# A change to a kernel

A Trainium2 kernel in raw Bass. Each change is traced through the code before it is run; then its result is given, and at the end why.

## The inputs

From the reference program:

~~~python
D_MODEL = 1024
BATCH = 1
SEQ = 128
DEPTH = 2
DEC_BATCH = 1
DEC_SEQ = 512
PAST_LEN = 128
GRID_W = 64
N_MIXERS = 2
N_ATTN_LAYERS = (DEPTH + 1) // 2
N_SSM_LAYERS = DEPTH // 2
N_HEADS = 16
N_KV_HEADS = 4
HEAD_DIM = 64
Q_WIDTH = N_HEADS * HEAD_DIM
KV_WIDTH = N_KV_HEADS * HEAD_DIM
WINDOW = 128
BLOCK = 128
ROPE_BASE = 10000.0
SSM_WIDTH = D_MODEL
SSM_GROUP = 16
N_GROUPS = SSM_WIDTH // SSM_GROUP
STATE = 64
SSM_CHUNK = 128
D_FF = -(-8 * D_MODEL // (3 * 256)) * 256
DN_ALPHA = (2 * DEPTH) ** 0.25
DN_BETA = (8 * DEPTH) ** -0.25
LN_EPS = 1e-5
NEG_INF = -1e30
kernel_name = "hybrid_swa_s5_diffusion_step"
~~~

The reference program's inputs, by name, type and shape:

~~~text
x_prompt: float32 [1, 128, 1024]
x_sample: float32 [1, 512, 1024]
cache_k: float32 [1, 1, 128, 4, 64]
cache_v: float32 [1, 1, 128, 4, 64]
state_ssm_re: float32 [1, 1, 2, 64, 64]
state_ssm_im: float32 [1, 1, 2, 64, 64]
c: float32 [1, 1024]
c_ctx: float32 [1024]
w_ada: float32 [2, 1024, 6144]
b_ada: float32 [2, 6144]
ln_g: float32 [2, 2, 1024]
ln_b: float32 [2, 2, 1024]
w_qkv: float32 [1, 1024, 1536]
w_o: float32 [1, 1024, 1024]
attn_sink: float32 [1, 16]
ssm_w_in: float32 [1, 1024, 1024]
ssm_lam_re: float32 [1, 2, 64, 64]
ssm_lam_im: float32 [1, 2, 64, 64]
ssm_log_dt: float32 [1, 2, 64]
ssm_b_re: float32 [1, 2, 64, 64, 16]
ssm_b_im: float32 [1, 2, 64, 64, 16]
ssm_c_re: float32 [1, 2, 64, 16, 64]
ssm_c_im: float32 [1, 2, 64, 16, 64]
ssm_d: float32 [1, 1024]
ssm_w_glu: float32 [1, 1024, 2048]
ssm_w_out: float32 [1, 1024, 1024]
ffn_w1: float32 [2, 1024, 2816]
ffn_w3: float32 [2, 1024, 2816]
ffn_w2: float32 [2, 2816, 1024]
~~~

## The kernel

This version passes the check below. Parts that the changes do not touch are left out, as marked.

~~~python
from contextlib import ExitStack, nullcontext
import numpy as np
import concourse.bass as bass
from concourse import mybir
ACT = mybir.ActivationFunctionType
ALU = mybir.AluOpType
F32 = mybir.dt.float32
F32R = mybir.dt.float32r
P = 128
D = 1024
KT = D // P
CTX = 128
LAT = 512
TOK = CTX + LAT
HALF = TOK // 2
FF = 2816
HEADS = 16
KV_HEADS = 4
HD = 64
GROUPS = 64
GCH = 16
STATE = 64
CHUNK = 8
NCHUNK = TOK // CHUNK
CCH = CTX // CHUNK
LCH = LAT // CHUNK
ALPHA = 4.0 ** 0.25
LN_EPS = 1e-5
SCALE = HD ** -0.5
NEG = -1e30
# ... lines 31 to 36 left out
for _ph, (_f0, _n) in enumerate(PHASES):
    STAGES += [(f"up0{_ph}", 2 * _n), (f"down0{_ph}", 8)]
STAGES += [("win", 8), ("glu", 16), ("wout", 8)]
for _ph, (_f0, _n) in enumerate(PHASES):
    STAGES += [(f"up1{_ph}", 2 * _n), (f"down1{_ph}", 8)]
BASE, COUNT = {}, {}
_at = 0
for _name, _n in STAGES:
    BASE[_name], COUNT[_name] = _at, _n
    _at += _n
PANELS = _at
ADA = 2 * MODQ
ADA_FIRST, ADA_SECOND = 2 * KT, MODQ + 2 * KT
ADA_SECOND_AT, ADA_THIRD_AT = BASE["wo"] + SLOTS, BASE["glu"] + SLOTS
def ada_before(name):
    return ADA_FIRST if name == "qkv" else ADA_SECOND if BASE[name] < BASE["glu"] else ADA
PAIRS_BEFORE, _at = {}, 0
for _name, _n in STAGES:
    PAIRS_BEFORE[_name] = _at
    if _name.startswith("up") or _name == "glu":
# ... lines 57 to 69 stand in the diff
    ang = np.stack([(t // 64).astype(np.float32)[:, None] * inv, (t % 64).astype(np.float32)[:, None] * inv])
    rope = np.zeros((2, P, LAT), np.float32)
    for p in range(P):
        axis, half, f = (p % HD) // 32, (p % 32) // 16, p % 16
        rope[0, p] = np.cos(ang[axis, :, f])
        rope[1, p] = np.sin(ang[axis, :, f]) * (1.0 if half else -1.0)
    return {"k_ident": ident, "k_masks": masks, "k_rope": rope}
class Chain:
    def __init__(self, eng, sem):
        self.eng, self.sem, self.n, self.i, self.per = eng, sem, 0, None, 0
    def value(self):
        return self.n if self.i is None else self.n + self.i * self.per
    def link(self, ins):
        self.n += 1
        ins.then_inc(self.sem, 1)
# ... lines 85 to 90 left out
def hybrid_step(nc, I, O):
    ctx = ExitStack()
    with ctx:
        def psum(name, shape):
            return ctx.enter_context(nc.psum_tensor(name, shape, F32))
        def sem(name):
            return ctx.enter_context(nc.semaphore(name))
        top = [((nc.sbuf_base + 63) // 64) * 64]
        def place(name, shape, dt=F32, at=None):
            size = int(np.prod(shape[1:])) * 4
            size = (size + 31) // 32 * 32
            where = top[0] if at is None else at
            t = nc.alloc_sbuf_tensor_at(name, shape, dt, offset=where)
            if at is None:
                top[0] += size
            return t, where + size
        def sb(name, shape, dt=F32):
            return place(name, shape, dt)[0]
        X = sb("X", [P, KT, TOK])
# ... lines 110 to 122 left out
        XH = sb("XH", [P, KT, TOK], F32R)
        XL = sb("XL", [P, KT, TOK], F32R)
        AR, AI = sb("AR", [P, 2, GROUPS]), sb("AI", [P, 2, GROUPS])
        H0, FINS = sb("H0", [P, 2, GROUPS]), sb("FINS", [P, 2, GROUPS])
        common_end = top[0]
        HH, e = place("HH", [P, KT, TOK], F32R, at=common_end)
        HL, e = place("HL", [P, KT, TOK], F32R, at=e)
        GT, e = place("GT", [P, 2, TOK], at=e)
        HT, ffn_end = place("HT", [P, 2, TOK], at=e)
        ACC, _e = place("ACC", [P, TOK], at=nc.sbuf_usable_end // 32 * 32 - 4 * TOK)
        SQ, e = place("SQ", [P, 2, TOK], at=common_end)
        YT, e = place("YT", [P, 2, TOK], at=e)
        XM, e = place("XM", [P, 2, TOK], at=e)
        RSTD, e = place("RSTD", [P, TOK], at=e)
        RT, e = place("RT", [P, TOK], at=e)
        STD, ln_end = place("STD", [P, TOK], at=e)
# ... lines 139 to 152 stand in the diff
        CV, e = place("CV", [P, 2 * P], at=e)
        SINK, e = place("SINK", [P, HEADS], at=e)
        STAT, e = place("STAT", [P, 8, 8], at=e)
        xh_at = common_end - 4 * 512 - 2 * KT * TOK * 4
        G, e = place("G", [P, 2, 2, 8, 9, GCH], at=xh_at)
        BTS, e = place("BTS", [P, 2, 8, 2, P], at=e)
        BBS, e = place("BBS", [P, 2, 2, 8, GCH], at=e)
        assert e <= common_end - 4 * 512
        Q1, e = place("Q1", [P, 8, 6, GCH], at=e)
        assert e <= common_end - 4 * 512
        acc_at = nc.sbuf_usable_end // 32 * 32 - 4 * TOK
        early = acc_at - 4 * (4 * GROUPS * GCH) - 4 * (4 * STATE + 8 * P + 12 * STATE + 8 + D)
        assert early >= ffn_end
        LAM, e = place("LAM", [GROUPS, 2, 2, STATE], at=early)
        ZR, e = place("ZR", [GROUPS, P], at=e)
# ... lines 168 to 197 left out
        ST, st_end = place("ST", [P, TOK // CHUNK + 2, 2, GROUPS], at=common_end + 4 * KT * TOK)
        UT, _e = place("UT", [P, KT, TOK], at=common_end + 4 * KT * TOK)
        YC, e = place("YC", [NCHUNK, 2, CHUNK, P], at=common_end + 4 * KT * TOK)
        YIN, e = place("YIN", [P, KT, TOK], at=e)
# ... lines 202 to 213 left out
        U_SCR = nc.dram_tensor("u_scratch", (D, TOK), F32, kind="Internal").ap()
        OUTN, _e = place("OUTN", [P, 2, D], at=common_end)
        assert e <= nc.sbuf_usable_end, (e, nc.sbuf_usable_end)
        PS = psum("PS", [P, 8, 512])
        PSF = PS[:, :, :].rearrange("p b n -> p (b n)")
        def halves(bank):
            return PS[:, bank:bank + 2, 0:HALF]
# ... lines 221 to 236 left out
        attn_in = sem("attn_in")
# ... lines 238 to 245 left out
        mt_in = sem("mt_in")
        mods_ps = sem("mods_ps")
        mods_read = sem("mods_read")
        ada_done = sem("ada_done")
        x_t = sem("x_t")
        x_ready = sem("x_ready")
        xm_ready = sem("xm_ready")
        xh_ready = sem("xh_ready")
        xl_ready = sem("xl_ready")
        ln_sum, ln_mean, ln_cent = sem("ln_sum"), sem("ln_mean"), sem("ln_cent")
        ln_sq, ln_sqsum, ln_std = sem("ln_sq"), sem("ln_sqsum"), sem("ln_std")
        ln_y, ln_x = sem("ln_y"), sem("ln_x")
        out_t, out_a, out_v = sem("out_t"), sem("out_a"), sem("out_v")
        out_dma = [sem(f"out_dma{u}") for u in range(2)]
        kv_out = sem("kv_out")
# ... lines 261 to 267 stand in the diff
             "in", "a", "v", "t", "g", "kern_ps", "ks_copied", "ks", "bp", "bpv", "bt_ps", "bt",
             "inc_ps", "inc_a", "inc_v", "scan_t", "scan", "ent_a", "ent_v", "y_ps", "y", "yt_ps",
             "fin_ps", "fin", "fin_out", "gelu", "gelu_hi", "gelu_lo")]
        cp_out, bt_out, ks_out = [[sem(f"s5_{x}_out{u}") for u in range(2)] for x in ("cp", "bt", "ks")]
        u_out, u_in = [[sem(f"s5_u_{x}{half}") for half in range(2)] for x in ("out", "in")]
        bt_in = [sem(f"s5_bt_in{u}") for u in range(2)]
        cp_in = [sem(f"s5_cp_in{u}") for u in range(2)]
        pchain = Chain(nc.gpsimd, pool_chain)
        def loop(eng, trips):
            return eng.Fori(0, trips) if trips > 1 else nullcontext(0)
        def panel_parts(name, i, u):
            full = RAW[:, u, :, :]
            if name == "qkv":
                w = I["w_qkv"][0].rearrange("(k p) n -> p k n", p=P)
                if isinstance(i, int) and i == 2:
                    return [(full, w[:, :, D + P * u:D + P * u + P])]
                return [(RAW[:, u, :, HD * h:HD * h + HD], w[:, :, bass.ds(512 * i + 256 * h + HD * u, HD)])
                        for h in range(2)]
            if name == "wo":
                w = I["w_o"][0].rearrange("(b h j d) n -> b h d j n", b=2, h=2, j=4)
                return [(RAW[HD * h:HD * h + HD, u, 4 * b:4 * b + 4, :], w[b, h][:, :, bass.ds(512 * i + P * u, P)])
                        for b in range(2) for h in range(2)]
            if name.startswith("up"):
                layer, ph = int(name[2]), int(name[3])
                w = I["ffn_w1" if u % 2 == 0 else "ffn_w3"][layer].rearrange("(k p) n -> p k n", p=P)
                return [(full, w[:, :, bass.ds(PHASES[ph][0] * P + 256 * i + P * (u // 2), P)])]
            if name.startswith("down"):
                layer, ph = int(name[4]), int(name[5])
                f0, n = PHASES[ph]
                w = I["ffn_w2"][layer].rearrange("(k p) n -> p k n", p=P)
                return [(RAW[:, u, 0:n, :], w[:, f0:f0 + n, bass.ds(512 * i + P * u, P)])]
            if name == "glu":
                w = I["ssm_w_glu"][0].rearrange("(k p) (v c n) -> p k v c n", p=P, v=2, n=P)
                src = w[:, :, 1 - u % 2, bass.ds(2 * i + u // 2, 1), :]
                return [(full, src.rearrange("p k a n -> p k (a n)"))]
            w = I["ssm_w_in" if name == "win" else "ssm_w_out"][0].rearrange("(k p) n -> p k n", p=P)
            return [(full, w[:, :, bass.ds(512 * i + P * u, P)])]
        def load_turn(sp, name, i, first=False, after_ada=0):
            for u in range(SLOTS):
# ... lines 307 to 309 left out
                elif not first:
# ... lines 311 to 318 left out
        def load_ada(sp, first, count, dense=None):
            layer, col = divmod(first, MODQ)
            w = I["w_ada"][layer].rearrange("(u k p) n -> u p k n", p=P, u=SLOTS)
            def body(i, peeled=False):
                for u in range(SLOTS):
                    if not peeled:
                        sp.wait_ge(ada_done, first + SLOTS * i + u - SLOTS + 1)
# ... lines 326 to 331 left out
            if dense is None:
# ... lines 333 to 338 left out
        def split_hi(n, u, ada, first=False):
            nc.scalar.wait_ge(raw_in[u], (n - u) * 16 + 64 + ada * 16)
            if not first:
                nc.scalar.wait_ge(pe_done, n - SLOTS + 1)
            nc.scalar.activation(WH[:, u], RAW[:, u], ACT.Copy).then_inc(hi_ready, 1)
        def split_lo(n, u):
            nc.vector.wait_ge(hi_ready, n + 1)
            nc.vector.tensor_tensor(WL[:, u], RAW[:, u], WH[:, u].bitcast(F32), ALU.subtract).then_inc(lo_ready, 1)
# ... lines 347 to 355 left out
        def pe_stage(pe, name, moving_h, moving_l, kt=KT, ready=None, count=0):
            base = BASE[name]
            def tile(u, k):
                for w, m, start, stop in ((WH, moving_h, k == 0, False), (WH, moving_l, False, False),
                                          (WL, moving_h, False, k == kt - 1)):
# ... lines 361 to 371 left out
            for k in range(kt):
                pe.wait_ge(ready, count + k + 1)
                for u in range(SLOTS):
                    ins = tile(u, k)
                    if k == kt - 1:
                        ins.then_inc(pe_done, 1)
            with loop(pe, COUNT[name] // SLOTS - 1) as i:
                for u in range(SLOTS):
                    split_panel(base + SLOTS * (i + 1) + u)
                    for k in range(kt):
                        ins = tile(u, k)
                    ins.then_inc(pe_done, 1)
        def pe_ada(pe, group, bank):
# ... lines 385 to 388 left out
            for k in range(2):
                for u in range(SLOTS):
                    if k == 0:
                        pe.wait_ge(raw_in[u], 64 * (group + 1) + 16 * before)
                    ins = nc.tensor.matmul(PS[QUAD * u:QUAD * u + QUAD, bank, :], SC[:, 2 * u + k, :],
# ... lines 394 to 397 left out
        ADA_PARTS = [(0, 0, 2, 3, 0), (0, 2, 6, 7, 0), (1, 0, 2, 7, P), (1, 2, 6, 7, 0)]
        GROUPS_IN = [4, 12, 16, 24]
        def act_rows(group, bank):
# ... lines 401 to 406 left out
            a.activation(ROWS[:, :], PS[:, bank, :], ACT.Copy).then_inc(rows_read, 1)
        def pool_ada(part):
            g = nc.gpsimd
            layer, first, end, bank, c0 = ADA_PARTS[part]
# ... lines 411 to 418 left out
            n = (end - first) * KT
            for s in range(2):
                for u in range(SLOTS):
                    row = (2 * u + s) * n
                    g.dma_start(MT[row % P:row % P + n, part % 2, row // P], M_SCR[layer, s, u].rearrange("(q p) -> q p", p=P)
                                [first * KT:end * KT, :]).then_inc(mt_in, 16)
# ... lines 425 to 437 left out
        def pe_mods(pe, part):
            layer, first, end, bank, c0 = ADA_PARTS[part]
            n = 2 * (end - first) * KT
# ... lines 441 to 443 left out
            for half, c in folds:
                ins = nc.tensor.matmul(PS[:, bank, c0:c0 + n], MT[:, part % 2, half, :], IDENT[:, c:c + n],
                                       start=((half, c) == folds[0]), stop=((half, c) == folds[-1]))
            ins.then_inc(mods_ps, 1)
        def pe_ffn(pe, layer, r):
            for ph, (_first, n) in enumerate(PHASES):
                up, down = f"up{layer}{ph}", f"down{layer}{ph}"
                pe_stage(pe, up, XH, XL, ready=xl_ready, count=r * KT)
# ... lines 452 to 465 left out
        v_link = vchain.link
        def act_gated(name, func):
            base = BASE[name]
            def body(i, last):
                for c in range(2):
# ... lines 471 to 477 left out
                    nc.scalar.activation(HH[:, bass.ds(2 * i + c, 1), :].rearrange("p a t -> p (a t)"),
                                         HT[:, c, :], ACT.Copy).then_inc(hid_hi, 1)
            stage_loop(nc.scalar, name, body)
        def dve_gated(name, pairs_before):
            base = BASE[name]
            def body(i, last):
                for c in range(2):
                    n = base + SLOTS * i + 2 * c
                    pair = pairs_before + 2 * i + c
                    nc.vector.wait_ge(silu_done, pair + 1)
                    nc.vector.wait_ge(pe_done, n + 2)
                    if pairs_before:
                        nc.vector.wait_ge(hid_lo, pair - 1)
# ... lines 491 to 495 left out
                    nc.vector.wait_ge(hid_hi, pair + 1)
                    one = bass.ds(2 * i + c, 1)
                    nc.vector.tensor_tensor(HL[:, one, :].rearrange("p a t -> p (a t)"), HT[:, c, :],
                                            HH[:, one, :].rearrange("p a t -> p (a t)").bitcast(F32),
                                            ALU.subtract).then_inc(hid_lo, 1)
# ... lines 501 to 508 left out
        def stream_parts(permuted):
            if not permuted:
                return [(0, 0, slice(0, CTX), slice(0, CTX)), (1, 0, slice(CTX, HALF), slice(CTX, HALF)),
                        (1, 1, slice(0, HALF), slice(HALF, TOK))]
            return [(s, h, cs, h) for h in range(2) for s, cs in ((0, slice(0, CCH)), (1, slice(CCH, NCHUNK)))]
        norm_after = [BASE["wo"] + 8, BASE["down02"] + 8, BASE["wout"] + 8, BASE["down12"] + 8]
        def dve_residual(name, layer, gate):
# ... lines 516 to 522 left out
            def body(i, last):
                for u in range(SLOTS):
# ... lines 525 to 528 left out
                    for s, b, cols, where in stream_parts(layer == 1):
                        if layer == 0:
                            src, dst = PS[:, 2 * u + b, cols], tile[:, where]
# ... lines 532 to 537 left out
                    if sums:
                        k = SLOTS * i + u
                        if k:
                            v_link(add_to_sum(k - 1))
# ... lines 542 to 562 left out
        def dve_mods(part):
            v = nc.vector
            layer, first, end, bank, c0 = ADA_PARTS[part]
            q = slice(first * KT, end * KT)
            n = (end - first) * KT
            if part:
                v.wait_ge(mods_ps, max(part, 2))
                src = PS[:, bank, c0:c0 + 2 * n].rearrange("p (s q) -> p q s", s=2)
# ... lines 571 to 577 left out
            for sixth in range(first, end):
                cols = MODS[:, layer, sixth * KT:(sixth + 1) * KT, :]
                if sixth % 3 == 1:
                    v_link(v.tensor_scalar(cols, cols, 1.0, None, ALU.add))
                if sixth % 3 == 2:
                    v_link(v.tensor_scalar(cols, cols, 1.0 / ALPHA, None, ALU.mult))
        def perm_view(tile):
            return tile.rearrange("p (t c) -> p t c", c=NCHUNK)
        def dve_norm(q):
            v = nc.vector
            v.wait_ge(ln_mean, q + 1)
            for k in range(KT):
                v.tensor_tensor(by_half(X[:, k, :]), by_half(X[:, k, :]), halves(0), ALU.subtract).then_inc(ln_cent, 1)
            v.wait_ge(ln_std, 2 * q + 2)
            v_link(v.tensor_tensor(RT[:, :], RSTD[:, :], RSTD[:, :], ALU.mult))
            v_link(v.scalar_tensor_tensor(out=by_half(RT[:, :]), in0=halves(2), scalar=LN_EPS / ALPHA ** 2,
                                          in1=by_half(RT[:, :]), op0=ALU.add, op1=ALU.mult))
            v_link(v.tensor_scalar(RT[:, :], RT[:, :], -0.5, 1.5, ALU.mult, ALU.add))
            v_link(v.tensor_tensor(RSTD[:, :], RSTD[:, :], RT[:, :], ALU.mult))
# ... lines 597 to 623 left out
        def dve_modulate(r, layer, shift, before):
            v = nc.vector
            def low(k):
                v.wait_ge(xh_ready, KT * r + k + 1)
                v.tensor_tensor(XL[:, k, :], XM[:, k % 2, :], XH[:, k, :].bitcast(F32), ALU.subtract).then_inc(xl_ready, 1)
            for k in range(KT):
# ... lines 630 to 634 left out
                for s in range(2):
                    if r < 2:
                        cols = slice(0, CTX) if s == 0 else slice(CTX, TOK)
                        src, dst = X[:, k, cols], XM[:, k % 2, cols]
                    else:
                        cols = slice(0, CCH) if s == 0 else slice(CCH, NCHUNK)
# ... lines 641 to 647 left out
        def act_high(r, k):
            a = nc.scalar
            a.wait_ge(xm_ready, KT * r + k + 1)
            a.activation(XH[:, k, :], XM[:, k % 2, :], ACT.Copy).then_inc(xh_ready, 1)
        def dve_norm_modulate(q, r, layer, shift):
            dve_norm(q)
            def before(k):
                if k == 0:
                    dve_norm_scale(q, 0)
                if k < KT - 1:
                    dve_norm_scale(q, k + 1)
                nc.vector.wait_ge(ln_x, KT * q + k + 1)
            dve_modulate(r, layer, shift, before)
        def act_norm_modulate(q, r):
            act_norm(q)
            act_norm_shift(q, 0)
            for k in range(KT):
                if k < KT - 1:
# ... lines 666 to 676 stand in the diff
            t = lambda bank, col, src: nc.tensor.transpose(PS[:, bank, P * col:P * col + P], src, IDENT[:, :])
            for bank in range(2):
                for b in range(2):
                    for d in range(2):
                        c0 = CTX + P * (2 * bank + b)
                        ins = t(bank, 2 * b + d, QKVT[:, 10 + d, c0:c0 + P])
                ins.then_inc(att_t, 1)
            for d in range(2):
                t(2, d, QKVT[:, 10 + d, 0:CTX])
                ins = t(2, 2 + d, QKVT[:, 8 + d, 0:CTX])
            ins.then_inc(att_t, 1)
            for d in range(2):
                ins = t(3, d, CK[:, P * d:P * d + P])
            ins.then_inc(att_t, 1)
        def act_attention_start():
# ... lines 692 to 698 stand in the diff
            a.activation(KN[:, :], PS[:, 2, 2 * P:4 * P], ACT.Copy).then_inc(att_kv, 1)
            a.wait_ge(att_t, 4)
            a.activation(KCT[:, :, :].rearrange("p b d -> p (b d)"), PS[:, 3, 0:2 * P], ACT.Copy).then_inc(att_kv, 1)
        SWAP_HALVES = [(p + 16) % 32 for p in range(32)]
        def dve_rotate(out, src, cos, sin, swap):
            v = nc.vector
            v_link(v.stream_shuffle(swap, src, SWAP_HALVES))
            v_link(v.tensor_tensor(swap, swap, sin, ALU.mult))
            v_link(v.tensor_tensor(out, src, cos, ALU.mult))
            return v.tensor_tensor(out, out, swap, ALU.add)
        def dve_attention_start():
            v = nc.vector
            v.wait_ge(psum_free, qkv_end)
            v.wait_ge(attn_in, 16 * ATTN_DMAS)
# ... lines 713 to 732 stand in the diff
            sin = ROPE[:, 1, tok].unsqueeze(1).to_broadcast([P, 4, P])
            if turn >= 4:
                v.wait_ge(att_s, 8 * (turn - 2) + 8)
# ... lines 736 to 758 stand in the diff
            v_link(v.reciprocal(STAT[:, 7, c:c + 4], STAT[:, 6, c:c + 4]))
            for j in range(4):
# ... lines 761 to 786 stand in the diff
            for j in range(4):
                a.activation(S[:, c + j, 0:width], S[:, c + j, 0:width], ACT.Exp, bias=STAT[:, 2, c + j:c + j + 1],
                             scale=SCALE, accum_out=STAT[:, 4, c + j:c + j + 1]).then_inc(att_exp, 1)
# ... lines 790 to 829 stand in the diff
                for j in range(4):
                    pe.wait_ge(att_p, 4 * t + j + 1)
                    if 4 * t + j >= 2:
                        pe.wait_ge(att_pt, 4 * t + j - 1)
                    for k in range(kt):
                        ins = nc.tensor.transpose(PS[:, 4 + j % 2, P * k:P * k + P],
                                                  S[:, 4 * (t % 2) + j, P * k:P * k + P], IDENT[:, :])
                    ins.then_inc(att_tr, 1)
# ... lines 838 to 850 stand in the diff
        def complex_mult(eng, chn, out_re, out_im, ar, ai, br, bi, t1, t2, minus_bi=None):
            chn.link(eng.tensor_tensor(t1, ar, br, ALU.mult))
            chn.link(eng.tensor_tensor(t2, ai, bi, ALU.mult))
            chn.link(eng.tensor_tensor(out_re, t1, t2, ALU.subtract))
            chn.link(eng.tensor_tensor(t1, ar, bi if minus_bi is None else minus_bi, ALU.mult))
            chn.link(eng.tensor_tensor(t2, ai, br, ALU.mult))
            return eng.tensor_tensor(out_im, t1, t2, ALU.add if minus_bi is None else ALU.subtract)
        def pool_ssm_start(g):
            g.wait_ge(att_ol, len(STEPS))
            by_group = lambda a: a.rearrange("d g p -> g d p")
            g.dma_start(LAM[:, 0], by_group(I["ssm_lam_re"][0])).then_inc(ssm_in, 16)
            g.dma_start(LAM[:, 1], by_group(I["ssm_lam_im"][0])).then_inc(ssm_in, 16)
            g.dma_start(GM[:, 4], by_group(I["state_ssm_re"][0, 0])).then_inc(ssm_in, 16)
            g.dma_start(GM[:, 5], by_group(I["state_ssm_im"][0, 0])).then_inc(ssm_in, 16)
            for d in range(2):
                g.dma_start(LDT[:, d:d + 1], I["ssm_log_dt"][0, d].rearrange("(g a) -> g a", a=1)).then_inc(ssm_in, 16)
            for r, nm in enumerate(("re", "im")):
                for d in range(2):
                    rows = slice(STATE * d, STATE * d + STATE)
                    g.dma_start(BN[rows, r], I["ssm_b_" + nm][0, d].rearrange("g p m -> p g m")).then_inc(ssm_in, 16)
                    g.dma_start(CN[:, r, :, d, :], I["ssm_c_" + nm][0, d].rearrange("g n p -> (g n) p")
                                 .rearrange("(T q) p -> q T p", q=P)).then_inc(ssm_in, 16)
            g.dma_start(DB[:, :], I["ssm_d"][0:1, :].to_broadcast([GCH, D])).then_inc(ssm_in, 16)
# ... lines 874 to 884 left out
        def act_ssm_start():
            a = nc.scalar
            a.wait_ge(ssm_t, 1)
            a.activation(AC[:, :, :], PS[:, 0, 0:6 * GROUPS].rearrange("p (a g) -> p a g", g=GROUPS), ACT.Copy).then_inc(ssm_a, 1)
            for n in range(4):
                a.wait_ge(ssm_t, 2 + n)
                a.activation(CT[:, n // 2, 4 * (n % 2):4 * (n % 2) + 4, :].rearrange("p a n -> p (a n)"),
                             PS[:, 4 + n, :], ACT.Copy).then_inc(ssm_a, 1)
            a.wait_ge(ssm_v, 4)
            a.activation(POWB[0:64], POW[0:64, :, 0:8, :][:, :, ::-1, :], ACT.Copy).then_inc(ssm_a, 1)
            a.activation(POWB[64:P], POW[64:P, :, 0:8, :], ACT.Copy).then_inc(ssm_a, 1)
            a.activation(POWC[0:64, 0:2], POW[0:64], ACT.Copy).then_inc(ssm_a, 1)
            a.activation(POWC[0:64, 2], POW[0:64, 1], ACT.Copy, scale=-1.0).then_inc(ssm_a, 1)
            a.activation(POWC[64:P, 0:2], POW[64:P][:, :, ::-1, :], ACT.Copy).then_inc(ssm_a, 1)
            a.activation(POWC[64:P, 2], POW[64:P, 1][:, ::-1, :], ACT.Copy, scale=-1.0).then_inc(ssm_a, 1)
        def dve_discretise():
# ... lines 901 to 909 left out
            chn.link(ts(T1[:, :], ZI[:, :], 1.0 / (2 * np.pi), None, ALU.mult))
# ... lines 911 to 933 left out
            chn.link(tt(gm(3), gm(3), T3[:, :], ALU.subtract))
# ... lines 935 to 986 left out
        def dve_kernels(T, slot):
# ... lines 988 to 990 left out
            v_link(v.tensor_tensor(mid, mid, KM[:, slot], ALU.add))
            v.tensor_tensor(mid, mid, DI[:, bass.ds(8 * T, 8), :], ALU.add).then_inc(ks_ready, 1)
        def dve_prep(i, slot, first):
# ... lines 994 to 999 left out
            if not first:
# ... lines 1001 to 1005 left out
            if not first:
                v.wait_ge(bt_ps, 4 * T - 4)
            v.wait_ge(g_ready, 2 * T + 2)
            complex_mult(v, vchain, *inputs_powers(T, slot, slice(POOL_GROUPS, 8), w(W1, 8, 2), w(W2, 8, 2))).then_inc(bpv_ready, 1)
            v.wait_ge(bpv_ready, T + 1)
            if not first or slot:
                dve_kernels(T - 1, 1 - slot)
        def pool_prep(T):
# ... lines 1014 to 1017 left out
            complex_mult(g, pchain, *inputs_powers(T, T % 2, slice(0, POOL_GROUPS), Q1[:, :, :, :], Q2[:, :, :, :])).then_inc(bp_ready, 1)
# ... lines 1019 to 1022 left out
        def act_prep(i, slot, first):
# ... lines 1024 to 1026 left out
            for d in range(2):
                rows = slice(64 * d, 64 * d + 64)
                a.dma_start(C_SCR[bass.ds(T, 1)][:, rows].rearrange("a p (g n) -> p (a g) n", n=P),
                            G[rows, slot, :, :, 1 - d:9 - d, :].rearrange("p r g k n -> p (r g) (k n)")).then_inc(cp_out[slot], 16)
            a.wait_ge(kern_ps, 16 * T + 16)
            if not first:
                a.wait_ge(ks_out[slot], 16 * i)
            bwd, fwd = [PS[0:GCH, b:b + 2, :].rearrange("m b (g n) -> m (b g) n", n=P) for b in (4, 6)]
            a.activation(KS[:, slot, :, 0:7 * GCH], bwd[:, :, 0:7 * GCH], ACT.Copy).then_inc(ks_copied, 1)
            a.activation(KS[:, slot, :, 7 * GCH:15 * GCH], fwd, ACT.Copy).then_inc(ks_copied, 1)
            a.activation(KM[:, slot], bwd[:, :, 7 * GCH:P], ACT.Copy).then_inc(ks_copied, 1)
            if not first:
                a.wait_ge(bt_out[slot], 16 * i)
            for n in range(4):
                a.wait_ge(bt_ps, 4 * T + n + 1)
                a.activation(BTS[:, slot, 2 * n:2 * n + 2, :, :].rearrange("p g r n -> p (g r n)"), PS[:, n, :], ACT.Copy).then_inc(bt_ready, 1)
# ... lines 1043 to 1045 left out
            if not first or slot:
                store_kernels(T - 1, 1 - slot)
        def pe_prep(i, slot, first):
# ... lines 1049 to 1051 left out
            if not first or slot:
                pe.wait_ge(ks_copied, 3 * T)
            for g in range(8):
                for d in range(2):
                    rows = FWD if d else BWD
                    for r in range(2):
                        c0 = P * (g % 4)
                        ins = nc.tensor.matmul(PS[0:GCH, 4 + 2 * d + g // 4, c0:c0 + P], BBS[rows, slot, r, g, :],
                                               G[rows, slot, r, g, 1 - d:9 - d, :].rearrange("p k n -> p (k n)"),
# ... lines 1061 to 1064 left out
            if not first or slot:
# ... lines 1066 to 1071 left out
        def over_batches(eng, body, chn=None, per=0):
            for slot in range(2):
                body(0, slot, True)
            with eng.Fori(1, NB // 2) as i:
                if chn is not None:
# ... lines 1077 to 1079 left out
                if chn is not None:
                    chn.leave(NB // 2 - 1)
        def scan_views():
            return [(FWD, slice(0, CCH), slice(1, 1 + CCH)), (FWD, slice(CCH, NCHUNK), slice(CCH + 2, CCH + 2 + LCH)),
                    (BWD, slice(0, CCH), slice(CCH, 0, -1)), (BWD, slice(CCH, NCHUNK), slice(CCH + 1 + LCH, CCH + 1, -1))]
        def entering_views():
            return [(FWD, slice(0, CCH), slice(0, CCH)), (FWD, slice(CCH, NCHUNK), slice(CCH + 1, CCH + 1 + LCH)),
                    (BWD, slice(0, CCH), slice(CCH - 1, None, -1)), (BWD, slice(CCH, NCHUNK), slice(CCH + LCH, CCH, -1))]
        def load_u8(eng, half):
            eng.wait_ge(u_out[half], 16 * 4)
            gs = slice(32 * half, 32 * half + 32)
# ... lines 1091 to 1093 left out
        def pool_ssm(g):
# ... lines 1095 to 1109 left out
            for r, nm in enumerate(("new_re", "new_im")):
# ... lines 1111 to 1120 left out
        def pe_ssm(pe):
            pe.wait_ge(psum_free, BASE["win"] + KT)
            for T in range(NB):
# ... lines 1124 to 1128 left out
                for g in range(8):
                    for r in range(2):
                        c0 = 256 * (g % 2) + P * r
                        ins = nc.tensor.matmul(PS[:, 4 * (T % 2) + g // 2, c0:c0 + NCHUNK], BT[:, T % 2, g, r, :],
# ... lines 1133 to 1166 left out
        def scan_inputs(engine, T, parts, done):
            engine.wait_ge(inc_ps, T + 1)
            for rows, chunks, slots in parts:
                src = PS[rows, 4 * (T % 2):4 * (T % 2) + 4, :].rearrange("p b (g r c) -> p (b g) r c", g=2, r=2)[:, :, :, chunks]
                dst = ST[rows, slots, :, 8 * T:8 * T + 8].rearrange("p c r g -> p g r c")
                if engine is nc.scalar:
                    ins = engine.activation(dst, src, ACT.Copy)
# ... lines 1174 to 1176 left out
        def entering(engine, T, parts, done):
            for rows, chunks, slots in parts:
                src = ST[rows, slots, :, 8 * T:8 * T + 8].rearrange("p c r g -> p r g c")
                dst = ENT[rows, :, 8 * T:8 * T + 8, chunks]
                if engine is nc.scalar:
                    ins = engine.activation(dst, src, ACT.Copy)
# ... lines 1183 to 1185 left out
        def act_ssm():
# ... lines 1187 to 1197 left out
            for T in range(NB + 1):
                if T < NB:
# ... lines 1200 to 1202 left out
                    a.activation(YC[:, T % 2].rearrange("c t (g n) -> c g t n", n=GCH),
                                 PSF[0:NCHUNK, 1024 * (T % 2):1024 * (T % 2) + 1024].rearrange("c (g t n) -> c g t n", g=8, n=GCH),
                                 ACT.Copy).then_inc(y_ready, 1)
# ... lines 1206 to 1209 left out
            a.activation(FIN[:, :, :].rearrange("g r n -> g (r n)"), PS[0:GROUPS, 0, 0:2 * P], ACT.Copy).then_inc(fin_ready, 1)
            a.wait_ge(y_ps, NB)
            for m in range(KT):
                a.wait_ge(gelu_done, m + 1)
                a.activation(XH[:, m, :], YIN[:, m, :], ACT.Copy).then_inc(gelu_hi, 1)
        def dve_ssm():
# ... lines 1216 to 1218 left out
            v_link(v.memset(ST[:, 0, :, :], 0.0))
            v_link(v.tensor_copy(ST[:, CCH + 1, :, :], H0[:, :, :]))
# ... lines 1221 to 1225 left out
            def run(trips, first, n, count0):
                with loop(v, trips) as i:
                    for u in range(UN):
                        c = count0 + 4 * UN * i + 4 * u
                        s = first + UN * i + u
# ... lines 1231 to 1254 left out
            for m in range(KT):
                v.wait_ge(gelu_hi, m + 1)
                v.tensor_tensor(XL[:, m, :], YIN[:, m, :], XH[:, m, :].bitcast(F32), ALU.subtract).then_inc(gelu_lo, 1)
        def XBANK(k):
            return 4 + 2 * (k % 2)
        def act_out(a):
            for b in range(5):
# ... lines 1262 to 1264 left out
                a.activation(OUTN[:, b % 2, 0:512], PS[:, 2 * (b % 4), :], ACT.Copy).then_inc(out_a, 1)
# ... lines 1266 to 1282 left out
        block = ctx.enter_context(nc.Block())
        @block.sync
        def _(sp):
            rows = [(0, 0, I["b_ada"].rearrange("l (q p) -> (l q) p", p=P)),
                    (0, 96, I["ln_g"].rearrange("l i (k p) -> (l i k) p", p=P)),
                    (1, 0, I["ln_b"].rearrange("l i (k p) -> (l i k) p", p=P)),
                    (1, 32, I["c_ctx"].rearrange("(k p) -> k p", p=P)),
                    (1, 40, I["c"].rearrange("b (k p) -> (b k) p", p=P)),
                    (1, 48, I["ssm_d"].rearrange("b (k p) -> (b k) p", p=P))]
            for t, r, src in rows:
                sp.dma_start(SV[r:r + src.shape[0], t, :], src).then_inc(small_in, 16)
            sp.dma_start(IDENT[:, :], I["k_ident"]).then_inc(const_in, 16)
# ... lines 1295 to 1306 left out
                    load_outputs_matrices(sp)
                    for i in range(1, COUNT[name] // SLOTS):
                        load_turn(sp, name, i, after_ada=ADA if i == 1 else 0)
                else:
                    load_stage(sp, name)
            for b in range(5):
                sp.wait_ge(out_a, b + 1)
                sp.wait_ge(out_v, b + 1)
                dst = O["y_prompt"][0] if b == 0 else O["y_sample"][0][P * (b - 1):P * b, :]
                sp.dma_start(dst, OUTN[:, b % 2, :]).then_inc(out_dma[b % 2], 16)
            sp.wait_ge(out_dma[0], 48)
            sp.wait_ge(out_dma[1], 32)
            sp.wait_ge(kv_out, 32)
        @block.scalar
        def _(a):
# ... lines 1322 to 1329 stand in the diff
            a.dma_start(CV[:, :], I["cache_v"][0, 0].rearrange("s h d -> s (h d)")).then_inc(attn_in, 16)
            a.dma_start(SINK[:, :], I["attn_sink"][0:1, :].to_broadcast([P, HEADS])).then_inc(sink_in, 16)
            a.wait_ge(sv_t, 1)
            a.activation(PV1[:, :], PS[:, 0, 0:P], ACT.Copy).then_inc(pv_ready, 1)
            a.activation(PV2[:, :], PS[:, 1, 0:56], ACT.Copy).then_inc(pv_ready, 1)
            a.wait_ge(pv_ready, 2)
            a.wait_ge(memset_done, 3)
            a.activation(SC[:, :, 0:2].rearrange("p k s -> p s k"), PV2[:, 32:48].rearrange("p (s k) -> p s k", s=2), ACT.Silu).then_inc(silu_c, 1)
            for k in range(KT):
                a.wait_ge(x_t, k + 1)
                a.activation(X[:, k, :], PSF[:, XBANK(k) * 512:XBANK(k) * 512 + TOK], ACT.Copy).then_inc(x_ready, 1)
            for group in range(GROUPS_IN[0]):
                act_rows(group, 3)
            for u in range(SLOTS):
                split_hi(u, u, first=True, ada=ADA_FIRST)
# ... lines 1345 to 1374 left out
        @block.vector
        def _(v):
# ... lines 1377 to 1387 left out
            dve_store("qkv", QKVT)
# ... lines 1389 to 1422 left out
        @block.gpsimd
        def _(g):
            g.wait_ge(att_kv, 4)
            g.dma_start(O["new_k"][0, 0].rearrange("s h d -> s (h d)"), KN[:, :]).then_inc(kv_out, 16)
            g.dma_start(O["new_v"][0, 0].rearrange("s h d -> s (h d)"), VN[:, 0, :]).then_inc(kv_out, 16)
# ... lines 1428 to 1437 left out
        @block.tensor
        def _(pe):
# ... lines 1440 to 1455 left out
            pe_stage(pe, "qkv", XH, XL, ready=xl_ready)
# ... lines 1457 to 1461 left out
            pe.wait_ge(att_ol, len(STEPS))
            pe_stage(pe, "wo", XH, XL, ready=xl_ready)
# ... lines 1464 to 1470 left out
            pe_stage(pe, "win", XH, XL, ready=xl_ready, count=2 * KT)
            pe_ssm(pe)
            pe_stage(pe, "glu", XH, XL, ready=gelu_lo)
# ... lines 1474 to 1478 left out
OUTPUTS = {"y_prompt": (1, CTX, D), "y_sample": (1, LAT, D), "new_k": (1, 1, CTX, KV_HEADS, HD),
           "new_v": (1, 1, CTX, KV_HEADS, HD), "new_re": (1, 1, 2, GROUPS, STATE), "new_im": (1, 1, 2, GROUPS, STATE)}
def kernel(**inputs):
# ... lines 1482 to 1484 left out
    arrays = {n: np.ascontiguousarray(a) for n, a in inputs.items()}
# ... lines 1486 to 1492 left out
~~~

## The check

Each version is built for the chip and then run in the instruction-level simulator with its race detector on. The run must end, and the outputs must be finite and agree with the reference within bounds. A version can fail by a data race, a semaphore race, a deadlock, NaN or inf, wrong values, a read of memory that it has not written, or a refusal by the build. The simulator fills memory that was never written with NaN and refuses most reads of bytes that still belong to an earlier tile.

## Change 1, to the kernel above

~~~diff
--- before.py
+++ after.py
@@ -57,13 +57,12 @@
         _at += _n // 2
 def host_constants():
     ident = np.eye(P, dtype=np.float32)
-    masks = np.zeros((4, P, 4 * P), np.float32)
+    masks = np.zeros((P, 7 * P), np.float32)
     q = np.arange(P)[:, None]
     k = np.arange(P)[None, :]
-    masks[:, :, P:2 * P] = np.where(k >= q, 0.0, NEG)
-    masks[:, :, 3 * P:] = np.where(k <= q, 0.0, NEG)
-    masks[0, :, P:2 * P] = NEG
-    masks[3, :, 3 * P:] = NEG
+    masks[:, P:2 * P] = np.where(k >= q, 0.0, NEG)
+    masks[:, 3 * P:4 * P] = np.where(k <= q, 0.0, NEG)
+    masks[:, 6 * P:] = np.where(k <= q, 0.0, NEG)
     t = np.arange(LAT)
     nf = HD // 4
     inv = np.power(np.float32(10000.0), -np.arange(nf, dtype=np.float32) / np.float32(nf)).astype(np.float32)
@@ -139,14 +138,14 @@
         XN, e = place("XN", [P, 5, D], at=ln_end)
         SV, e = place("SV", [P, 2, P], at=e)
         QKVT, e = place("QKVT", [P, 12, TOK], at=common_end)
-        VN, e = place("VN", [P, 7, 2 * P], at=e)
-        KR, e = place("KR", [P, 2, LAT + 2 * P], at=e)
+        VN, e = place("VN", [P, 5, 2 * P], at=e)
+        KR, e = place("KR", [P, 2, LAT], at=e)
         KCT, e = place("KCT", [P, 2, P], at=e)
         QR, e = place("QR", [P, 2, 4, P], at=e)
         S, e = place("S", [P, 8, 4 * P], at=e)
         PT, e = place("PT", [P, 4, 4, P], at=e)
         KN, _e = place("KN", [P, 2 * P], at=e - 4 * 2 * P)
-        MASK, e = place("MASK", [P, 4, 4 * P], at=e)
+        MASK, e = place("MASK", [P, 7 * P], at=e)
         ROPE, e = place("ROPE", [P, 2, LAT], at=e)
         SWAP, e = place("SWAP", [P, LAT], at=e)
         CK, e = place("CK", [P, 2 * P], at=e)
@@ -261,7 +260,7 @@
         (att_t, att_kv, att_qrot, att_s, att_max, att_stat, att_exp, att_p, att_tr, att_pt,
          att_pv, att_oh, att_ol) = [sem("att_" + x) for x in (
              "t", "kv", "qrot", "s", "max", "stat", "exp", "p", "tr", "pt", "pv", "oh", "ol")]
-        ATTN_DMAS = 8
+        ATTN_DMAS = 5
         (ssm_in, ssm_a, ssm_v, ssm_t, g_ready, kern_ps, ks_copied, ks_ready, bp_ready, bpv_ready, bt_ps, bt_ready,
          inc_ps, inc_a, inc_v, scan_t, scan_done, ent_a, ent_v, y_ps, y_ready, yt_ps, fin_ps,
          fin_ready, fin_out, gelu_done, gelu_hi, gelu_lo) = [sem("s5_" + x) for x in (
@@ -666,11 +665,14 @@
                     act_norm_shift(q, k + 1)
                 act_high(r, k)
         qkv_end = BASE["wo"]
-        STEPS = [(block, B, h) for block in (None, 0, 1, 2, 3) for B in range(2) for h in range(2)]
-        ADA_STEPS = [0, 1, 2, 3] + list(range(4, 20, 2))
+        STEPS = [(block, B, pair) for block in (None, 0, 1, 2, 3) for B in range(2) for pair in range(2)]
+        HEADS_OF = [(j, h) for j in range(2) for h in range(2)]
+        ADA_STEPS = list(range(4, 16))
         assert len(ADA_STEPS) == GROUPS_IN[2] - GROUPS_IN[0]
         def key_tiles(block):
-            return 1 if block is None else 4
+            return 1 if block is None else 4 if block in (1, 2) else 3
+        def first_key(block):
+            return max(block - 1, 0)
         def pe_attention_start(pe):
             pe.wait_ge(psum_free, qkv_end)
             pe.wait_ge(attn_in, 16 * ATTN_DMAS)
@@ -692,7 +694,7 @@
             a = nc.scalar
             for bank in range(2):
                 a.wait_ge(att_t, bank + 1)
-                a.activation(VN[:, 2 + 2 * bank:4 + 2 * bank, :].rearrange("p b d -> p (b d)"), PS[:, bank, :],
+                a.activation(VN[:, 1 + 2 * bank:3 + 2 * bank, :].rearrange("p b d -> p (b d)"), PS[:, bank, :],
                              ACT.Copy).then_inc(att_kv, 1)
             a.wait_ge(att_t, 3)
             a.activation(VN[:, 0, :], PS[:, 2, 0:2 * P], ACT.Copy).then_inc(att_kv, 1)
@@ -713,20 +715,22 @@
             v.wait_ge(sink_in, 16)
         def dve_keys(B):
             v = nc.vector
-            v_link(v.memset(VN[:, 1 + 5 * B, :], 0.0))
-            v_link(v.memset(KR[:, B, 0:P], 0.0))
-            v_link(v.memset(KR[:, B, P + LAT:], 0.0))
-            v_link(dve_rotate(KR[:, B, P:P + LAT], QKVT[:, 8 + B, CTX:TOK], ROPE[:, 0, :], ROPE[:, 1, :], SWAP[:, :]))
+            v_link(dve_rotate(KR[:, B, :], QKVT[:, 8 + B, CTX:TOK], ROPE[:, 0, :], ROPE[:, 1, :], SWAP[:, :]))
         def queries(block, B):
             first = 0 if block is None else block * P + CTX
             return QKVT[:, 4 * B:4 * B + 4, bass.ds(first, P)]
-        def attended(T, block, B, rows):
+        def attended(T, block, B, pair):
             first = 0 if block is None else block * P + CTX
-            return T[rows, 4 * B:4 * B + 4, first:first + P]
-        def pv_out(h):
-            return PS[HD * h:HD * h + HD, 6, :].rearrange("p (j q) -> p j q", j=4)
+            return T[:, 4 * B + 2 * pair:4 * B + 2 * pair + 2, first:first + P]
+        def pv_out():
+            return PS[:, 6, 0:2 * P]
+        def by_head(row):
+            return row.rearrange("p (j h) -> p j h", h=2)
+        def mask(block):
+            first = 4 * P if block == 0 else 0
+            return MASK[:, first:first + P * key_tiles(block)]
         def dve_queries(t):
-            block, B, h = STEPS[t]
+            block, B, pair = STEPS[t]
             v, turn = nc.vector, t // 2
             tok = slice(block * P, block * P + P)
             cos = ROPE[:, 0, tok].unsqueeze(1).to_broadcast([P, 4, P])
@@ -736,23 +740,23 @@
             dve_rotate(QR[:, turn % 2, :, :], queries(block, B), cos, sin,
                        SWAP[:, :].rearrange("p (a t) -> p a t", a=4)).then_inc(att_qrot, 1)
         def dve_mask(t):
-            block, B, h = STEPS[t]
+            block, B, pair = STEPS[t]
             v, width, c = nc.vector, P * key_tiles(block), 4 * (t % 2)
             if t >= 2:
                 v.wait_ge(att_tr, 4 * (t - 2) + 4)
             for j in range(4):
                 v.wait_ge(att_s, 4 * t + j + 1)
-                v.tensor_tensor_reduce(out=S[:, c + j, 0:width], in0=PS[:, j, 0:width], in1=MASK[:, block or 0, 0:width],
+                v.tensor_tensor_reduce(out=S[:, c + j, 0:width], in0=PS[:, j, 0:width], in1=mask(block),
                                        scale=1.0, scalar=-3.0e38, op0=ALU.add, op1=ALU.max,
                                        accum_out=STAT[:, 0, c + j:c + j + 1]).then_inc(att_max, 1)
             v.wait_ge(att_max, 4 * t + 4)
-            row = lambda r: STAT[:, r, c:c + 4]
-            sink = SINK[:, 8 * B + 4 * h:8 * B + 4 * h + 4]
+            row = lambda r: by_head(STAT[:, r, c:c + 4])
+            sink = SINK[:, 8 * B:8 * B + 8].rearrange("p (h j) -> p j h", h=2)[:, 2 * pair:2 * pair + 2, :]
             v_link(v.scalar_tensor_tensor(out=row(1), in0=row(0), scalar=SCALE, in1=sink, op0=ALU.mult, op1=ALU.max))
             v_link(v.tensor_scalar(row(2), row(1), -1.0, None, ALU.mult))
             v.tensor_tensor(row(3), sink, row(1), ALU.subtract).then_inc(att_stat, 1)
         def dve_normalize(t):
-            block, B, h = STEPS[t]
+            block, B, pair = STEPS[t]
             v, width, c = nc.vector, P * key_tiles(block), 4 * (t % 2)
             v.wait_ge(att_exp, 5 * t + 5)
             v_link(v.tensor_tensor(STAT[:, 6, c:c + 4], STAT[:, 4, c:c + 4], STAT[:, 5, c:c + 4], ALU.add))
@@ -761,26 +765,25 @@
                 v.tensor_scalar(S[:, c + j, 0:width], S[:, c + j, 0:width], STAT[:, 7, c + j:c + j + 1], None,
                                 ALU.mult).then_inc(att_p, 1)
         def dve_attended(t):
-            block, B, h = STEPS[t]
-            rows = slice(HD * h, HD * h + HD)
+            block, B, pair = STEPS[t]
             nc.vector.wait_ge(att_oh, t + 1)
-            nc.vector.tensor_tensor(attended(XL, block, B, rows), pv_out(h), attended(XH, block, B, rows).bitcast(F32),
-                                    ALU.subtract).then_inc(att_ol, 1)
+            nc.vector.tensor_tensor(attended(XL, block, B, pair), pv_out().rearrange("p (j q) -> p j q", j=2),
+                                    attended(XH, block, B, pair).bitcast(F32), ALU.subtract).then_inc(att_ol, 1)
         def dve_attention():
             dve_mask(0)
             for t in range(len(STEPS)):
                 dve_normalize(t)
+                if t:
+                    dve_attended(t - 1)
                 if t + 1 < len(STEPS):
                     dve_mask(t + 1)
                 if t < 2:
                     dve_keys(t)
                 if t + 2 < len(STEPS) and t % 2 == 0 and STEPS[t + 2][0] is not None:
                     dve_queries(t + 2)
-                if t:
-                    dve_attended(t - 1)
             dve_attended(len(STEPS) - 1)
         def act_exp(t):
-            block, B, h = STEPS[t]
+            block, B, pair = STEPS[t]
             a, width, c = nc.scalar, P * key_tiles(block), 4 * (t % 2)
             a.wait_ge(att_stat, t + 1)
             a.activation(STAT[:, 5, c:c + 4], STAT[:, 3, c:c + 4], ACT.Exp).then_inc(att_exp, 1)
@@ -790,40 +793,46 @@
         def act_attention():
             a = nc.scalar
             act_exp(0)
-            for t, (block, B, h) in enumerate(STEPS):
+            for t, (block, B, pair) in enumerate(STEPS):
                 kt = key_tiles(block)
                 if t:
                     a.wait_ge(att_pv, t)
                 if t == 4:
                     a.wait_ge(kv_out, 32)
-                for j in range(4):
-                    a.wait_ge(att_tr, 4 * t + j + 1)
-                    a.activation(PT[:, 0:kt, j, :], PS[:, 4 + j % 2, 0:P * kt].rearrange("p (k q) -> p k q", k=kt),
+                for i, (j, h) in enumerate(HEADS_OF):
+                    a.wait_ge(att_tr, 4 * t + i + 1)
+                    a.activation(PT[:, 0:kt, 2 * h + j, :], PS[:, 4 + i % 2, 0:P * kt].rearrange("p (k q) -> p k q", k=kt),
                                  ACT.Copy).then_inc(att_pt, 1)
                 if t + 1 < len(STEPS):
                     act_exp(t + 1)
                 if t in ADA_STEPS:
                     act_rows(GROUPS_IN[0] + ADA_STEPS.index(t), 7)
                 a.wait_ge(att_pv, t + 1)
-                a.activation(attended(XH, block, B, slice(HD * h, HD * h + HD)), pv_out(h), ACT.Copy).then_inc(att_oh, 1)
+                a.activation(attended(XH, block, B, pair), pv_out().rearrange("p (j q) -> p j q", j=2), ACT.Copy).then_inc(att_oh, 1)
         def pe_scores(pe, t):
-            block, B, h = STEPS[t]
-            rows = slice(HD * h, HD * h + HD)
-            if h == 0 and block is not None:
+            block, B, pair = STEPS[t]
+            kt = key_tiles(block)
+            if pair == 0 and block is not None:
                 pe.wait_ge(att_qrot, 2 * block + B + 1)
-            for j in range(4):
-                if t:
-                    pe.wait_ge(att_max, 4 * (t - 1) + j + 1)
-                keys = QKVT[rows, 8 + B, 0:CTX] if block is None else KCT[rows, B, :]
-                ins = nc.tensor.matmul(PS[:, j, 0:P], queries(block, B)[rows, j, :], keys, start=True, stop=True)
-                if block is not None:
-                    ins = nc.tensor.matmul(PS[:, j, P:4 * P], QR[rows, (t // 2) % 2, j, :],
-                                           KR[rows, B, P * block:P * block + 3 * P], start=True, stop=True)
-                ins.then_inc(att_s, 1)
+            for j in range(2):
+                for h in range(2):
+                    if t:
+                        pe.wait_ge(att_max, 4 * (t - 1) + 2 * j + h + 1)
+                    rows = slice(HD * h, HD * h + HD)
+                    keys = QKVT[rows, 8 + B, 0:CTX] if block is None else KCT[rows, B, :]
+                    ins = nc.tensor.matmul(PS[:, 2 * j + h, 0:P], queries(block, B)[rows, 2 * pair + j, :], keys,
+                                           start=True, stop=True)
+                    if block is None:
+                        ins.then_inc(att_s, 1)
+                for h in range(2 if block is not None else 0):
+                    rows = slice(HD * h, HD * h + HD)
+                    first = P * first_key(block)
+                    nc.tensor.matmul(PS[:, 2 * j + h, P:P * kt], QR[rows, (t // 2) % 2, 2 * pair + j, :],
+                                     KR[rows, B, first:first + P * (kt - 1)], start=True, stop=True).then_inc(att_s, 1)
         def pe_attention(pe):
             pe.wait_ge(att_kv, 5)
             pe_scores(pe, 0)
-            for t, (block, B, h) in enumerate(STEPS):
+            for t, (block, B, pair) in enumerate(STEPS):
                 if t + 1 < len(STEPS):
                     pe_scores(pe, t + 1)
                 kt = key_tiles(block)
@@ -838,13 +847,15 @@
                 if t in ADA_STEPS:
                     pe_ada(pe, GROUPS_IN[0] + ADA_STEPS.index(t), 7)
                 pe.wait_ge(att_pt, 4 * t + 4)
-                if t >= 2:
-                    pe.wait_ge(att_ol, t - 1)
-                c0 = P * B + HD * h
+                if t:
+                    pe.wait_ge(att_ol, t)
                 for k in range(kt):
-                    val = VN[:, 0, :] if block is None else CV[:, :] if k == 0 else VN[:, block + k, :]
-                    ins = nc.tensor.matmul(PS[HD * h:HD * h + HD, 6, :], val[:, c0:c0 + HD],
-                                           PT[:, k, :, :].rearrange("p j q -> p (j q)"), start=(k == 0), stop=(k == kt - 1))
+                    val = VN[:, 0, :] if block is None else CV[:, :] if k == 0 else VN[:, first_key(block) + k, :]
+                    for h in range(2):
+                        c0 = P * B + HD * h
+                        ins = nc.tensor.matmul(pv_out()[HD * h:HD * h + HD], val[:, c0:c0 + HD],
+                                               PT[:, k, 2 * h:2 * h + 2, :].rearrange("p j q -> p (j q)"),
+                                               start=(k == 0), stop=(k == kt - 1))
                 ins.then_inc(att_pv, 1)
         NB = GROUPS // 8
         FWD, BWD = slice(0, STATE), slice(STATE, P)
@@ -1322,8 +1333,7 @@
             for b in range(5):
                 src = I["x_prompt"][0] if b == 0 else I["x_sample"][0][P * (b - 1):P * b, :]
                 a.dma_start(XN[:, b, :], src).then_inc(x_in, 16)
-            for n in range(4):
-                a.dma_start(MASK[:, n, :], I["k_masks"][n]).then_inc(attn_in, 16)
+            a.dma_start(MASK[:, :], I["k_masks"]).then_inc(attn_in, 16)
             a.dma_start(ROPE[:, 0, :], I["k_rope"][0]).then_inc(attn_in, 16)
             a.dma_start(ROPE[:, 1, :], I["k_rope"][1]).then_inc(attn_in, 16)
             a.dma_start(CK[:, :], I["cache_k"][0, 0].rearrange("s h d -> s (h d)")).then_inc(attn_in, 16)
~~~

### Trace

1. Hunks in order.
- Host masks: four `[P, 4P]` masks become one `[P, 7P]` strip.
- Placement: VN 7→5 blocks, KR 768→512 columns, MASK 16→7 tiles; everything after VN moves down.
- `ATTN_DMAS` 8→5.
- STEPS: third field becomes `pair`. `ADA_STEPS` becomes 4..15. `key_tiles` gives 3 for blocks 0 and 3; `first_key` is new.
- `act_attention_start`: VN blocks 1..4.
- `dve_keys`: memsets removed. `attended`, `pv_out`, `by_head` and `mask` are new or changed; bank 6 narrows to 256 columns.
- `dve_mask`: mask slice, STAT and SINK views.
- `dve_attended` covers both heads and moves before `dve_mask(t + 1)`.
- `act_attention`: PT index `2 * h + j`.
- `pe_scores`: banks `2 * j + h`, separate h loops.
- `pe_attention`: `att_ol` wait t, PV over both heads.
- MASK arrives in one DMA.

2. Masks. Strip tile 1 is k>=q, tile 3 is k<=q, tile 6 is k<=q, the rest zero. Block None takes tile 0. Block 0 starts at 4P with width 3P: zero, zero, k<=q for context, block 0, block 1; it ends at 7P exactly. Blocks 1 and 2 take tiles 0..3: context, previous, own, next. Block 3 takes tiles 0..2: context, block 2 with k>=q, block 3 with zero. The dropped tiles were wholly NEG, so their exponentials were zero. The meaning is unchanged.

3. Do the K and V indices agree? KR starts at `P * first_key(block)` with width P(kt-1): block 0 has 0..256, block 1 has 0..384, block 2 has 128..512, block 3 has 256..512. All lie inside 512. V uses `VN[:, first_key(block) + k, :]`: block 0 reads 1, 2; block 1 reads 1, 2, 3; block 2 reads 2, 3, 4; block 3 reads 3, 4. ACT writes `VN[:, 1 + 2 * bank:3 + 2 * bank, :]`, giving blocks 0, 1 and then 2, 3 at slots 1..4, with slot 0 the context. Every slot read has a writer, so the removed memsets leave no unwritten bytes.

4. Placement, in bytes past `common_end`. LN buffers end at 23040, XN at 43520, SV at 44544. New: QKVT to 30720, VN 35840, KR 39936, KCT 40960, QR 45056, S 61440, PT 69632, MASK 73216, ROPE 77312, SWAP 79360, CK 80384, CV 81408, SINK 81472, STAT 81728. The early DMAs of MASK, ROPE, CK, CV and SINK begin at 69632, above SV's 44544, so they cannot hit live input. KN is the last 1024 bytes of PT, k=3 and indices 2, 3. PT k=3 is first written at block 1, t=8, after `if t == 4: a.wait_ge(kv_out, 32)`. The end was 90432 before, so space only shrinks. The LAM region placed at `early` is loaded only after `att_ol` 20.

5. DMA count: MASK 1, ROPE 2, CK 1, CV 1 make 5, matching `ATTN_DMAS = 5` and a wait for 80. The dram declaration for `k_masks` is in left-out lines; the printed host array and the SBUF tile both have shape (128, 896).

6. Head mapping. A head is (B, h, j4) with j4 = 2·pair + j. Scores use `queries(block, B)[rows, 2 * pair + j, :]` into bank 2j+h. DVE copies bank i to S slot c+i. The transpose of slot i goes to bank 4+i%2; `HEADS_OF` is (0,0),(0,1),(1,0),(1,1), so i=2j+h. PT holds 2h+j, and PV for h takes `PT[:, k, 2 * h:2 * h + 2, :]`, j=0,1, 256 columns. The output lands on partitions 64h.., matching `attended` tiles 4B+2pair+j. The sink is element 8B+4h+j4; the view "p (h j) -> p j h" cut at 2pair gives [P,2,2], the same (j,h) order as `by_head`. For B=0, pair=1, i=1 it gives j4=2, h=1 and index 6 = 4+2, correct.

7. Score increments. For block None each context matmul increments: four. For other blocks the context matmuls have no increment; the second h loop increments for bank 2j and then 2j+1. DVE waits `4 * t + j + 1` for bank j. The skill's TensorE page states that matmuls complete in program order, so the context part has landed too. PE waits `att_max` 4(t-1)+2j+h+1 before touching each bank. The second start=True in a bank clears bits and not data, and nothing accumulates there.

8. Can row tiles collide? h=0 and h=1 operate on rows 0-63 and 64-127, which may overlap in time. They write banks 2j and 2j+1. A given bank always has the same h, at every step. No two row tiles share a bank.

9. Bank 6: two PV groups are open at once, k outer and h inner. Does the start of h=1 clear the bits of h=0? Per the PSUM page of the Trainium skill, the cleared region is the bank by the quadrants written: h=0 has quadrants 0-1, h=1 has 2-3. The groups are independent. The contraction covers 128 rows for both, so they are column tiles and may share a bank on disjoint partitions. The operands are 64×256, matching the moving size.

10. Reuse of bank 6: `if t: pe.wait_ge(att_ol, t)` requires the DVE read of step t-1, which itself waits `att_oh` t, the ACT read. The old wait allowed one step in flight on the other partitions; now both halves are rewritten and the wait is tightened accordingly.

11. Does the tighter wait deadlock? Take t=5. PE needs `att_ol` 5 from `dve_attended(4)`, which sits in DVE iteration 5 after `dve_normalize(5)`. That needs exp(5), done in ACT iteration 4 from `att_stat` 6, set by `dve_mask(5)` in DVE iteration 4. `dve_mask(5)` follows `dve_attended(3)`, needing `att_oh` 4, the end of ACT iteration 3, which needs PV 3. PV 3 needs `att_ol` 3, from `dve_attended(2)` in DVE iteration 3. Each edge goes back. Start: t=0 has no wait; PV 1 needs `dve_attended(0)`, after `dve_normalize(1)`, whose exp(1) runs in ACT iteration 0. Last: PV 19 needs `dve_attended(18)` in iteration 19. `dve_mask(20)` does not exist, and the trailing call covers 19. No cycle.

12. ADA: `list(range(4, 16))` has 12 entries, as `GROUPS_IN[2] - GROUPS_IN[0]` = 12. PE and ACT use the same index and bank 7. PE emits group g in iteration t, ACT drains it after exp(t+1), and neither depends on a later group. Internal waits of `pe_ada`, `act_rows` and `pool_ada` are left out; the group numbers keep their order, and the old schedule already had consecutive steps 0..3. The pool's printed preface needs only `att_kv` 4 before t=4.

13. S, QR and STAT. `dve_queries` turn 4 waits `att_s` 24 = scores through step 5, the last reads of QR slot 0 by turn 2. S slot reuse waits `att_tr` for t-2. KR for B=0, 1 is rotated in DVE iterations 0, 1, before `dve_queries(4)` in iteration 2, whose `att_qrot` gates PE. SWAP has all 512 columns written by each shuffle before use.

14. The riskiest access is the shared bank 6 across both heads; `pe.wait_ge(att_ol, t)` together with the quadrant rule closes it. Second is the moved ADA schedule, whose inner waits are unseen. No printed line yields a fault, so the forecast is a pass.

Verdict before the run: it passes the check (chance of passing: 85 in 100).

### Result

The version passed the check. It also gave the right result on a Trainium2 chip.

## Why change 1 passed

A near version failed with a data race:

~~~text
PsumBankConflict: PSUM bank conflict (core 0): DVE READ(PS) and the earlier Activation READ(PS) both use PSUM bank 6, partitions 0-31, and nothing orders them: the earlier instruction is Activation instruction #80 and engine DVE is only synchronized with Activation instructions through #70.
Prior Instruction I-1324 : ACT Activation wait:S[att_pv]>=2 out=[dt.float32r@XH_63_set+1280:[[5120, 128], [640, 2], [1, 128]]] in=[dt.float32@PS_set+3328:[[4096, 128], [1, 256]], 0, 1, 0] func=ActivationFunctionType.Copy  update:S[att_oh]++1
[cut]
~~~

From that version to this one (the hunks that bear on the fault; 2 others are left out):

~~~diff
--- before.py
+++ after.py
@@ -723,6 +723,6 @@
             first = 0 if block is None else block * P + CTX
             return T[:, 4 * B + 2 * pair:4 * B + 2 * pair + 2, first:first + P]
-        def pv_out(t):
-            return PS[:, 6, 2 * P * (t % 2):2 * P * (t % 2) + 2 * P]
+        def pv_out():
+            return PS[:, 6, 0:2 * P]
         def by_head(row):
             return row.rearrange("p (j h) -> p j h", h=2)
@@ -768,5 +768,5 @@
             block, B, pair = STEPS[t]
             nc.vector.wait_ge(att_oh, t + 1)
-            nc.vector.tensor_tensor(attended(XL, block, B, pair), pv_out(t).rearrange("p (j q) -> p j q", j=2),
+            nc.vector.tensor_tensor(attended(XL, block, B, pair), pv_out().rearrange("p (j q) -> p j q", j=2),
                                     attended(XH, block, B, pair).bitcast(F32), ALU.subtract).then_inc(att_ol, 1)
         def dve_attention():
@@ -809,5 +809,5 @@
                     act_rows(GROUPS_IN[0] + ADA_STEPS.index(t), 7)
                 a.wait_ge(att_pv, t + 1)
-                a.activation(attended(XH, block, B, pair), pv_out(t).rearrange("p (j q) -> p j q", j=2), ACT.Copy).then_inc(att_oh, 1)
+                a.activation(attended(XH, block, B, pair), pv_out().rearrange("p (j q) -> p j q", j=2), ACT.Copy).then_inc(att_oh, 1)
         def pe_scores(pe, t):
             block, B, pair = STEPS[t]
@@ -848,11 +848,11 @@
                     pe_ada(pe, GROUPS_IN[0] + ADA_STEPS.index(t), 7)
                 pe.wait_ge(att_pt, 4 * t + 4)
-                if t >= 2:
-                    pe.wait_ge(att_ol, t - 1)
+                if t:
+                    pe.wait_ge(att_ol, t)
                 for k in range(kt):
                     val = VN[:, 0, :] if block is None else CV[:, :] if k == 0 else VN[:, first_key(block) + k, :]
                     for h in range(2):
                         c0 = P * B + HD * h
-                        ins = nc.tensor.matmul(pv_out(t)[HD * h:HD * h + HD], val[:, c0:c0 + HD],
+                        ins = nc.tensor.matmul(pv_out()[HD * h:HD * h + HD], val[:, c0:c0 + HD],
                                                PT[:, k, 2 * h:2 * h + 2, :].rearrange("p j q -> p (j q)"),
                                                start=(k == 0), stop=(k == kt - 1))
~~~

The easiest break is bank 6. `attended` now covers both heads on all 128 partitions, so ACT's copy into XH and DVE's subtraction for XL read the same quadrants at every step. Before the change they used `HD * h` rows, so neighbouring steps read different quadrants. The PSUM page says that two engines in one bank and quadrant collide even when both only read, whatever the columns.

The order now comes from `pe.wait_ge(att_ol, t)` ahead of PV t. DVE's read of step t-1 must finish before PE writes step t. ACT then reads behind `a.wait_ge(att_pv, t + 1)`, and DVE's own read of step t waits for `att_oh` t+1. Bank 6 therefore passes PE, ACT, DVE, PE.

The near version split the bank by columns with `2 * P * (t % 2)` and let PE run ahead on `att_ol` t-1. Its message names ACT's copy at `PS_set+3328` (6·512+256, the odd half) waiting `att_pv` 2, which is step 1. The DVE read is likely `dve_attended(0)`. Step 1 had no `att_ol` wait there, and disjoint columns do not separate accesses to a bank.

The two PV groups in bank 6 write quadrants 0-1 and 2-3, so by the PSUM page neither start clears the other's bits.

The trace in hindsight. The forecast was right. Step 10 decided it: it ties PV t to `att_ol` t, hence to both reads of step t-1. It treats the wait as guarding a rewrite and does not spell out that it also keeps ACT's read of step t off DVE's read of step t-1, the pair in the near version's message. Step 9 is false in "The operands are 64×256": the moving slice of PT is 128×256, the stationary slice 128×64, and only the output is 64×256. The result settles the doubt of step 12, whose inner ADA waits are left out, and of step 5 about the left-out declaration of `k_masks`. The chip run gave the right result too.

To carry over. When a change widens PSUM accesses from half the partitions to all of them, check every pair of engines on that bank again, reads against reads included, since disjoint columns of one bank do not replace a semaphore order.
